# A change to a kernel

A Trainium2 kernel in Tile. Each change is traced through the code before it is run; then its result is given, and at the end why.

## The inputs

From the reference program:

~~~python
D_MODEL = 1024
BATCH = 1
SEQ = 1024
DEPTH = 1
D_CONV = 256
CONV_KERNEL = 31
NSA_HEADS = 8
NSA_KV_HEADS = 2
HEAD_DIM = 64
GQ = NSA_HEADS // NSA_KV_HEADS
D_NSA = NSA_HEADS * HEAD_DIM
RWKV_HEADS = 4
RWKV_HEAD_DIM = 64
D_RWKV = RWKV_HEADS * RWKV_HEAD_DIM
D_MIX = D_CONV + D_NSA + D_RWKV
CMP_BLOCK = 32
CMP_STRIDE = 16
SEL_BLOCK = 64
TOP_N = 16
WINDOW = 512
Q_BLOCK = 128
FORCE_BONUS = 1.0e4
DECAY_LORA = 32
AAA_LORA = 32
GATE_LORA = 64
RWKV_GN_EPS = 64e-5
D_FF = 2816
FFN_CONV = 3
RMS_EPS = 1e-6
LN_EPS = 1e-5
NEG_INF = -1e30
TINY = 1e-30
CONV_COLS = 2 * D_CONV
KV_COLS = NSA_KV_HEADS * HEAD_DIM
NSA_COLS = D_NSA + 6 * KV_COLS + 3 * NSA_HEADS
RWKV_COLS = 3 * D_RWKV + DECAY_LORA + AAA_LORA + GATE_LORA
IN_COLS = CONV_COLS + NSA_COLS + RWKV_COLS
kernel_name = "hybrid_conv_nsa_rwkv7_trunk"
_first_inputs = setup_inputs
_narrow_inputs = setup_inputs
~~~

The reference program's inputs, by name, type and shape:

~~~text
x: float32 [1, 1024, 1024]
w_in: float32 [1, 1024, 2712]
w_out: float32 [1, 1024, 1024]
norm_mix: float32 [1, 1024]
norm_ffn: float32 [1, 1024]
norm_final: float32 [1024]
conv_dw_w: float32 [1, 31, 256]
conv_dw_b: float32 [1, 256]
conv_ln_g: float32 [1, 256]
conv_ln_b: float32 [1, 256]
cmp_pe_k: float32 [1, 32, 64]
cmp_pe_v: float32 [1, 32, 64]
cmp_w1_k: float32 [1, 2048, 64]
cmp_w2_k: float32 [1, 64, 64]
cmp_w1_v: float32 [1, 2048, 64]
cmp_w2_v: float32 [1, 64, 64]
rwkv_mu: float32 [1, 896]
rwkv_w0: float32 [1, 256]
rwkv_w2: float32 [1, 32, 256]
rwkv_a0: float32 [1, 256]
rwkv_a2: float32 [1, 32, 256]
rwkv_g2: float32 [1, 64, 256]
rwkv_k_k: float32 [1, 256]
rwkv_k_a: float32 [1, 256]
rwkv_r_k: float32 [1, 4, 64]
rwkv_ln_g: float32 [1, 256]
rwkv_ln_b: float32 [1, 256]
ffn_w_gate: float32 [1, 1024, 2816]
ffn_w_up: float32 [1, 1024, 2816]
ffn_conv_w: float32 [1, 3, 2816]
ffn_conv_b: float32 [1, 2816]
ffn_w_down: float32 [1, 2816, 1024]
~~~

## The kernel

This version passes the check below. Parts that the changes do not touch are left out, as marked.

~~~python
from contextlib import ExitStack
import numpy as np
import concourse.bass as bass
import concourse.tile as tile
from concourse import mybir
from concourse.masks import make_identity
F32 = mybir.dt.float32
F32R = mybir.dt.float32r
I32 = mybir.dt.int32
AF = mybir.ActivationFunctionType
ALU = mybir.AluOpType
AX = mybir.AxisListType
PSUM = bass.MemoryType.PSUM
T = 1024
D = 1024
P = 128
class K:
    def __init__(self, tc, a, out, ctx, bufs=None):
        self.tc, self.nc, self.a, self.out, self.ctx = tc, tc.nc, a, out, ctx
        self.B = dict(b2=20, wraw=2, whi=2, wlo=2, t4=4, rraw=2, cy=2, hx=12, ev=3, cv=2, lora=2, rb=20, at=2, pr=7, rt=2,
                      QS=2, pp=6, q8=2, pT=5, xn=8, h2=14, graw=2, prod=4, ft=4, u=4, wr2=4, wfh=3, wfl=3, S=2, p1=2, om=6, grow=2, pre=2, ap=(), wf=("own", "wf", "om"), hd=("vector",) * 4, tq=((0, 1, 2, 3),), ttag=("tr", "rw"),
                      mm=3, tr=2, av=1, rw=2, mm1=2, tr1=2, pm=2, early="00 01", ga=2, gb=1, gc=1, y=16, r4=15, ta=3, tb=4, mid=2, de=dict(S3="gpsimd", T3="vector", T1="gpsimd", T2="gpsimd", T4="vector", S1="gpsimd", S2="gpsimd", S4="gpsimd"), order=(7, 6, 5, 4, 0, 3, 2, 1), sc=0, pk=1280, st="sync", last=5, sub="gpsimd",  steps="lora r0 S00 conv taps V00 S01 keys q C00 V01 r1a cmp0 r1b cmp1 r1c S10 C01 V10 S11 C10 V11 C11", both=0, cm="gpsimd", rpu=(), wo="vector", tap=(0, 31), vt="cv", vs="vector", va={1: (0, 1), 3: (2, 3), 5: (4, 5), 7: (6, 7)}, vq="sync", vl=1, vw=1, t1=("pm", "tr1"), into={6: (6, 2), 4: (4, 2), 3: (3, 1), 2: (2, 1), 1: (1, 1), 0: (0, 1)})
        self.B.update(bufs or {})
        P_ = lambda n, **k: ctx.enter_context(tc.tile_pool(name=n, **k))
        self.cst = P_("cst", bufs=1)
        self.sm = P_("sm", bufs=4)
        self.big = P_("big", bufs=1)
        self.mcp = tc.tile_pool(name="mc", bufs=1)
        self.mc = self.mcp.__enter__()
        self.dram = P_("dram", bufs=1, space=bass.MemoryType.DRAM)
        self.uid = 0
        self.st = getattr(tc.nc, self.B["st"])
        self.xp = self.psp = None
    def phase(self, name, psum=True, sb=True):
        if sb:
            if self.xp:
                self.xp.__exit__(None, None, None)
            if name == "o":
                self.B["ev"] = 1
                self.xo = self.ctx.enter_context(self.tc.tile_pool(name="xo", bufs=1, side="right", reuse_waits="tile"))
            if name == "4":
                self.x3p.__exit__(None, None, None)
                self.x3p = self.tc.tile_pool(name="x4l", bufs=1, side="left", reuse_waits="tile")
                self.x4 = self.x3p.__enter__()
            if name == "o":
                self.mcp.__exit__(None, None, None)
                self.x3p = self.tc.tile_pool(name="x3", bufs=1, side="left", reuse_waits="tile")
                self.x3 = self.x3p.__enter__()
            self.xp = self.tc.tile_pool(name="x" + name, bufs=1, side="right", reuse_waits="tile")
            self.x = self.xp.__enter__()
        if psum:
            if self.psp:
                self.psp.__exit__(None, None, None)
            if name == "1":
                self.psrp = self.tc.tile_pool(name="psr", bufs=1, space=PSUM, reuse_waits="tile")
                self.psr = self.psrp.__enter__()
            self.psp = self.tc.tile_pool(name="ps" + name, bufs=1, space=PSUM, reuse_waits="tile")
            self.ps = self.psp.__enter__()
    def end(self):
        self.xp.__exit__(None, None, None)
        self.x3p.__exit__(None, None, None)
        self.psp.__exit__(None, None, None)
        self.psrp.__exit__(None, None, None)
    def _t(self, pool, shape, dt, tag, name):
        self.uid += 1
        return pool.tile(list(shape), dt, tag=tag, bufs=self.B[tag], name=f"{name or tag}_{self.uid}")
    def b2(self, shape=(P, 512), dt=F32, name=None):
        return self._t(self.big, shape, dt, "b2", name)
    def wt(self, shape, tag, dt=F32):
        return self._t(self.big, shape, dt, tag, None)
    def t4(self, shape=(P, 1056), dt=F32, name=None):
        return self._t(self.x, shape, dt, "t4", name)
    def rb(self, shape=(P, 512), dt=F32, name=None):
        return self._t(self.big, shape, dt, "rb", name)
    def rt(self, name=None):
        return self._t(self.mc, [P, 512], F32, "rt", name)
    def xt(self, shape, tag, dt=F32, name=None):
        return self._t(self.x, shape, dt, tag, name)
    def bank(self, tag, shape=(P, 512)):
        return self._t(self.psr if tag == "rw" else self.ps, shape, F32, tag, None)
    def small(self, shape, tag, dt=F32, bufs=4):
        self.uid += 1
        return self.sm.tile(list(shape), dt, tag=tag, bufs=bufs, name=f"{tag}_{self.uid}")
    def rsqrt(self, y, x, shape):
        v = self.nc.vector
        t = self.small(shape, "rs_t" + str(shape[1]))
        ti = t.bitcast(I32)
        v.tensor_scalar(ti, x.bitcast(I32), 1, None, op0=ALU.logical_shift_right)
        v.tensor_scalar(y.bitcast(I32), ti, -1, 0x5F3759DF, op0=ALU.mult, op1=ALU.add)
        h = self.small(shape, "rs_h" + str(shape[1]))
        v.tensor_scalar(h, x, -0.5, None, op0=ALU.mult)
        for _ in range(3):
            if shape[1] == 1:
                v.tensor_scalar(t, y, y, h, op0=ALU.mult, op1=ALU.mult)
            else:
                v.tensor_tensor(t, y, y, op=ALU.mult)
                v.tensor_tensor(t, t, h, op=ALU.mult)
            v.scalar_tensor_tensor(y, t, 1.5, y, op0=ALU.add, op1=ALU.mult)
    def split(self, hi, lo, src, eng="vector"):
        self.nc.scalar.activation(hi, src, AF.Copy)
        getattr(self.nc, eng).tensor_tensor(lo, src, hi.bitcast(F32), op=ALU.subtract)
    def consts(self):
        nc = self.nc
        self.idn = self.cst.tile([P, P], F32, name="idn")
        make_identity(nc, self.idn)
        self.ones = self.cst.tile([P, P], F32, name="ones")
        nc.vector.memset(self.ones, 1.0)
    def columns(self, dst, rows, halves=None):
        nc = self.nc
        raw = self.xt([P, 512], "ev", name="par")[:, 0:P]
        n = 0
        for ap in rows:
            m = ap.shape[0]
            nc.sync.dma_start(raw[n:n + m], ap)
            n += m
        pt = self.bank("mm1")
        nc.tensor.transpose(pt[:, 0:n], raw[0:n], self.idn[0:n, 0:n])
        h = n if halves is None else halves
        nc.scalar.activation(dst[:, 0:h], pt[:, 0:h], AF.Copy)
        if h < n:
            nc.scalar.activation(dst[:, h:n], pt[:, h:n], AF.Copy, scale=0.5)
    def params(self):
        nc, a = self.nc, self.a
        r = lambda n: a[n][0].rearrange("(j p) -> j p", p=P)
        one = [("mu", r("rwkv_mu")), ("r_kk", r("rwkv_k_k")), ("r_rk", a["rwkv_r_k"][0].rearrange("(j h) d -> j (h d)", h=2)),
               ("r_g", r("rwkv_ln_g")), ("r_b", r("rwkv_ln_b")), ("cb", r("conv_dw_b"))]
        half = [("w0h", r("rwkv_w0")), ("a0h", r("rwkv_a0")), ("r_kah", r("rwkv_k_a")), ("clg", r("conv_ln_g")), ("clb", r("conv_ln_b")),
                ("cw", a["conv_dw_w"][0].rearrange("t (j p) -> (t j) p", p=P))]
        n1, n = (sum(ap.shape[0] for _, ap in x) for x in (one, one + half))
        t = self.mc.tile([P, n], F32, name="par")
        o = 0
        for name, ap in one + half:
            setattr(self, name, t[:, o:o + ap.shape[0]])
            o += ap.shape[0]
        self.columns(t, [ap for _, ap in one + half], n1)
        self.cw = self.cw.rearrange("p (t j) -> p j t", j=2)
        self.mu1 = self.mc.tile([P, 7], F32, name="mu1")
        nc.gpsimd.tensor_scalar(self.mu1, self.mu, -1.0, 1.0, op0=ALU.mult, op1=ALU.add)
        self.r_ka1 = self.mc.tile([P, 2], F32, name="r_ka1")
        nc.gpsimd.tensor_scalar(self.r_ka1, self.r_kah, -1.0, 1.0, op0=ALU.mult, op1=ALU.add)
        t = self.cst.tile([P, 96], F32, name="fpar")
        self.columns(t, [a["ffn_conv_w"][0].rearrange("t (j p) -> (t j) p", p=P), r("ffn_conv_b"), r("norm_ffn")])
        self.fw = t[:, 0:66].rearrange("p (t j) -> p t j", t=3)
        self.fb, self.g2 = t[:, 66:88], t[:, 88:96]
    def norm_tiles(self, xs, both=False):
        nc = self.nc
        n = len(xs)
        ss = self.small([P, n], f"nss{n}")
        for i, xt in enumerate(xs):
            if both and i % 2:
                junk = self.xt([P, 512], "ev", name="junk").bitcast(mybir.dt.bfloat16)
                nc.vector.tensor_tensor_reduce(junk, xt, xt, 1.0, 0.0, ALU.mult, ALU.add, ss[:, i:i + 1])
            else:
                junk = self.xt([P, 512], "ev", name="junk").bitcast(mybir.dt.bfloat16)
                nc.scalar.activation(junk, xt, AF.Square, accum_out=ss[:, i:i + 1])
        v = self.small([P, n], f"nv{n}")
        nc.vector.tensor_scalar(v, ss, 1.0 / D, 1e-6, op0=ALU.mult, op1=ALU.add)
        r = self.small([P, n], f"nr{n}")
        self.rsqrt(r, v, [P, n])
        for i, xt in enumerate(xs):
            nc.vector.tensor_scalar(xt, xt, r[:, i:i + 1], None, op0=ALU.mult)
    def T_tiles(self, name, other):
        pool, tag, n = other
        ts = [self._t(pool, [P, 512], F32R, tag, name) if i < n else self.b2(dt=F32R, name=name) for i in range(32)]
        return [[[ts[(1 - h) * 16 + x * 8 + k] for k in range(8)] for h in range(2)] for x in range(2)]
    def T_tiles_of(self, xs, t0, g, hT, tags):
        nc = self.nc
        half, n = t0 // 4, len(xs) * P
        x = slice(t0 % 4 * P, t0 % 4 * P + n)
        for k in range(8):
            pt = self.bank(tags[k % len(tags)])
            for i, xt in enumerate(xs):
                nc.tensor.transpose(pt[:, i * P:(i + 1) * P], xt[:, k * P:(k + 1) * P], self.idn)
            hi, lo = hT[0][half][k][:, x], hT[1][half][k][:, x]
            nc.scalar.activation(hi, pt[:, 0:n], AF.Copy, scale=g[:, k:k + 1])
            nc.vector.scalar_tensor_tensor(lo, pt[:, 0:n], g[:, k:k + 1], hi.bitcast(F32), op0=ALU.mult, op1=ALU.subtract)
    def wload(self, aps, n):
        nc = self.nc
        his, los = [], []
        for u in range(2):
            raw = self.wt([P, 4, n], "wraw")
            for i, ap in enumerate(aps):
                m = n // len(aps)
                nc.sync.dma_start(raw[:, :, i * m:i * m + m], ap[u * 512:u * 512 + 512].rearrange("(k p) m -> p k m", p=P))
            hi = self.wt([P, 4, n], "whi", F32R)
            lo = self.wt([P, 4, n], "wlo", F32R)
            self.split(hi, lo, raw)
            his += [hi[:, k, :] for k in range(4)]
            los += [lo[:, k, :] for k in range(4)]
        return his, los
    def mm3(self, out, pairs, first=True, last=True, more=False):
        n = len(pairs)
        mm = lambda l, r, **k: self.nc.tensor.matmul(out, l, r, skip_group_check=more, **k)
        for i, (lh, ll, rh, rl) in enumerate(pairs):
            mm(lh, rh, start=first and i == 0, stop=False)
            mm(lh, rl, start=False, stop=False)
            mm(ll, rh, start=False, stop=last and i == n - 1)
    def proj_T(self, cols, hT, consume, n=P, tag="mm1", halves=(0, 1)):
        hi, lo = self.wload(cols if isinstance(cols, list) else [cols], n)
        for half in halves:
            pt = self.bank(tag)
            self.mm3(pt[:n], [(hi[k], lo[k], hT[0][half][k], hT[1][half][k]) for k in range(8)])
            consume(half, pt)
    def conv_proj(self, hT):
        nc, w = self.nc, self.a["w_in"][0]
        self.cy = []
        for j in range(2):
            th = [self.xt([P, 512], "ev") for _ in range(2)]
            def cg(half, pt):
                nc.scalar.activation(th[half], pt, AF.Tanh, scale=0.5)
            self.proj_T(w[:, 256 + j * P:256 + (j + 1) * P], hT, cg)
            y = self.xt([P, 30 + T], "cy")
            nc.gpsimd.memset(y[:, 0:30], 0.0)
            def cu(half, pt):
                nc.vector.scalar_tensor_tensor(y[:, 30 + half * 512:542 + half * 512], th[half], 1.0, pt, op0=ALU.add, op1=ALU.mult)
            self.proj_T(w[:, j * P:(j + 1) * P], hT, cu)
            self.cy.append(y)
    def conv_rest(self):
        nc = self.nc
        acc = [self.t4(name="cacc")[:, 0:T] for _ in range(2)]
        for j in range(2):
            y, t = self.cy[j], acc[j]
            m = self.B["tap"][j]
            for d in range(31):
                w = self.cw[:, j, d:d + 1]
                if d >= m and d == 0:
                    nc.vector.tensor_scalar(t, y[:, 0:T], w, self.cb[:, j:j + 1], op0=ALU.mult, op1=ALU.add)
                elif d >= m:
                    nc.vector.scalar_tensor_tensor(t, y[:, d:d + T], w, t, op0=ALU.mult, op1=ALU.add)
                elif d == 0:
                    nc.gpsimd.tensor_scalar(t, y[:, 0:T], w, self.cb[:, j:j + 1], op0=ALU.mult, op1=ALU.add)
                else:
                    for o in (0, 512):
                        z = self.xt([P, 512], "cv", name="ctap")
                        nc.scalar.activation(z, y[:, o + d:o + d + 512], AF.Copy, scale=w)
                        nc.gpsimd.tensor_tensor(t[:, o:o + 512], t[:, o:o + 512], z, op=ALU.add)
        for half in range(2):
            sl = slice(half * 512, half * 512 + 512)
            pm = self.bank("tr1")
# ... lines 240 to 256 left out
            for i in range(4):
                nc.vector.tensor_scalar(dg[:, i * P:(i + 1) * P], self.idn, r[:, i:i + 1], None, op0=ALU.mult)
            pr = self.bank("tr1")
            nc.tensor.matmul(pr, self.ones, dg, start=True, stop=True)
# ... lines 261 to 268 left out
    def rwkv_params(self):
        nc, a = self.nc, self.a
        self.lw_w = self.mc.tile([P, 256], F32, name="lw_w")
# ... lines 272 to 274 left out
        self.bones = self.mc.tile([P, P], F32, name="bones")
# ... lines 276 to 278 left out
        self.rH = [self.mc.tile([P, P], F32, name=f"rH{i}") for i in range(2)]
        for t in self.rH:
            nc.gpsimd.memset(t, 0.0)
        self.sN = self.mc.tile([P, 1024], F32, name="sN")
        self.sT, self.sI, self.sTT = (self.mc.tile([P, 32, 8], F32, name=n) for n in ("sT", "sI", "sTT"))
        self.sx = self.mc.tile([P, 80], F32, name="sx")
        self.DF = self.mc.tile([P, 16, 32], F32, name="DF")
# ... lines 286 to 289 left out
        self.rst = self.mc.tile([P, 512], F32, name="rst")
        nc.gpsimd.memset(self.rst, 1.0)
        nc.gpsimd.memset(self.rst.rearrange("p (c t) -> p c t", t=64)[:, :, 0:1], 0.0)
        self.gmask = self.mc.tile([P, P], F32, name="gmask")
# ... lines 294 to 317 left out
    def rwkv_lora(self, hT):
        nc, w = self.nc, self.a["w_in"][0]
        self.L = [self._t(self.mc, [P, 512], F32, "lora", None) for _ in range(2)]
        self.rw_shift(w[:, 2584:2712], hT, 6, [[(L, slice(0, 512))] for L in self.L])
        for L in self.L:
            nc.scalar.activation(L[0:32], L[0:32], AF.Tanh)
            nc.scalar.activation(L[64:128], L[64:128], AF.Tanh, scale=0.5)
            nc.vector.tensor_scalar(L[64:128], L[64:128], 0.5, 0.5, op0=ALU.mult, op1=ALU.add)
    def rwkv_proj(self, j, hT, which=(0, 1, 2)):
        w = self.a["w_in"][0]
        c0 = 1816 + j * P
        for x, c, m in [((0, 256, 2), (1, 0, 0), (2, 512, 4))[i] for i in which]:
            ts = [self.xt([P, 512], "ev", name="rkv") for _ in range(2)]
            self.rw_shift(w[:, c0 + c:c0 + c + 128], hT, m + j, [[(t, slice(0, 512))] for t in ts])
            for h in range(2):
                self.st.dma_start(self.rd[j][h][x], ts[h])
    def rwkv_prep(self, j, h):
# ... lines 335 to 344 left out
        L = self.L[h]
# ... lines 346 to 371 left out
        v.tensor_copy(u.PC, c3(Pt)[:, :, 63])
        kk = lw
        e.tensor_scalar(kk, rk, self.r_kk[:, js], None, op0=ALU.mult)
        sq = cum
        s.activation(sq, kk, AF.Square)
        pn = self.bank(tp)
        for i in range(4):
# ... lines 379 to 386 left out
        for i in range(4):
            pe.transpose(pb[:, i * P:i * P + P], rx[:, i * P:i * P + P], self.idn)
        tt(kk, kk, pb, op=ALU.mult)
        k2 = cum
        e.tensor_scalar(k2, tha, self.r_kah[:, js], self.r_ka1[:, js], op0=ALU.mult, op1=ALU.add)
        et(k2, k2, rk, op=ALU.mult)
        e.tensor_scalar(tha, tha, 0.5, 0.5, op0=ALU.mult, op1=ALU.add)
        for q in range(2):
            sl = slice(q * 256, q * 256 + 256)
            al = VAc[q][:, :, 1, :]
            v.scalar_tensor_tensor(al[:, :, 1:64], c3(kk[:, sl])[:, :, 1:64], -1.0, c3(Pt[:, sl])[:, :, 0:63], op0=ALU.mult, op1=ALU.mult)
            v.tensor_scalar(al[:, :, 0], c3(kk[:, sl])[:, :, 0], -1.0, None, op0=ALU.mult)
        u.r = self.rb([P, 8, 64], name="rP")
        u.AT = self._t(self.mc, [P, 8, 64], F32, "at", "AT")
        et(u.r, c3(rr), c3(Pt), op=ALU.mult)
        et(kk, kk, tha, op=ALU.mult)
        u.BK = []
        for q in range(2):
            sl = slice(q * 256, q * 256 + 256)
            BK = self.rb([P, 4, 2, 64], name="BK")
            et(BK[:, :, 0, :], c3(k2[:, sl]), c3(Pi[:, sl]), op=ALU.mult)
            et(BK[:, :, 1, :], c3(kk[:, sl]), c3(Pi[:, sl]), op=ALU.mult)
            u.BK.append(BK)
        v.scalar_tensor_tensor(k2, rr, self.r_rk[:, js], k2, op0=ALU.mult, op1=ALU.mult)
# ... lines 411 to 417 left out
    def rwkv_mats(self, u):
        nc = self.nc
        v, s, pe = nc.vector, nc.scalar, nc.tensor
        dn = self.dram.tile([32, 32, 32], F32, name=f"dn{u.j}{u.h}")
        u.dt = self.dram.tile([16, 32, 4, 8], F32, name=f"dt{u.j}{u.h}")
        u.dtt = self.dram.tile([32, 8, 4, 32], F32, name=f"dtt{u.j}{u.h}")
# ... lines 424 to 440 left out
        N = self.sN.rearrange("p (a b) -> p a b", b=32)
# ... lines 442 to 444 left out
        for q in range(2):
            VA = self.rb([P, 4, P], name="VA")
            KB = self.rb([P, 4, P], name="KB")
            BK = u.BK[q].rearrange("p c a t -> p c (a t)")
            v.tensor_tensor(BK, BK, u.PC[:, q * 4:q * 4 + 4].unsqueeze(2).to_broadcast([P, 4, P]), op=ALU.mult)
            for dst in (VA, KB):
                pt = self.bank(u.tp)
                for c in range(4):
                    x = u.VAc[q][:, c].rearrange("p a t -> p (a t)") if dst is VA else BK[:, c, :]
                    pe.transpose(pt[:, c * P:c * P + P], x, self.idn)
                s.activation(dst.rearrange("p c x -> p (c x)"), pt, AF.Copy)
            u.VA.append(VA)
# ... lines 457 to 471 left out
    def rwkv_solve(self, u):
        nc = self.nc
        s, pe = nc.scalar, nc.tensor
        TT = self.sN.rearrange("p (a b) -> p a b", b=64)
        DF = self.DF
# ... lines 477 to 481 left out
        pt = self.bank("rw")
# ... lines 483 to 486 left out
        pt = self.bank("rw")
# ... lines 488 to 497 left out
        for hp in range(2):
            x = slice(hp * 64, hp * 64 + 64)
            W = self.rt(name="W")
# ... lines 501 to 509 left out
    def rwkv_chain(self, u):
# ... lines 511 to 515 left out
        H = self.H
        py = self.bank("rw")
        for c in range(8):
            VA, KB = u.VA[c // 4][:, c % 4, :], u.KB[c // 4][:, c % 4, :]
# ... lines 520 to 542 left out
            H = None if last else Hn
# ... lines 544 to 546 left out
        v.tensor_reduce(m, y3(py), op=ALU.add, axis=AX.X)
        v.tensor_scalar(m, m, 1.0 / 64, None, op0=ALU.mult)
        yc = self.rt(name="gyc")
        v.tensor_tensor(y3(yc), y3(py), m.unsqueeze(2).to_broadcast([P, 8, 64]), op=ALU.subtract)
# ... lines 551 to 558 left out
        pt = self.bank("rw")
        for i in range(4):
            pe.transpose(pt[:, i * P:i * P + P], yc[:, i * P:i * P + P], self.idn)
        z = self.rt(name="gz")
        s.activation(z, pt, AF.Identity, scale=self.r_g[:, j:j + 1], bias=self.r_b[:, j:j + 1])
# ... lines 564 to 568 left out
    def attn_params(self):
        nc, a = self.nc, self.a
        self.cval = self.mc.tile([P, 1], F32, name="cval")
        nc.gpsimd.memset(self.cval, 1.0)
        nc.gpsimd.affine_select(out=self.cval, in_=self.cval, pattern=[[0, 1]], compare_op=ALU.is_ge, fill=0.0, base=-31, channel_multiplier=1)
        self.w2 = []
        for n in "kv":
            t = self.mc.tile([64, 64], F32, name="w2" + n)
            nc.sync.dma_start(t, a["cmp_w2_" + n][0])
            nc.gpsimd.tensor_scalar(t, t, 0.5, None, op0=ALU.mult)
            self.w2.append(t)
    def attn_masks(self):
        nc = self.nc
        def mask(shape, name, sels):
            t = self.x.tile(shape, F32, name=name)
            nc.gpsimd.memset(t, 0.0)
            for pat, base, cm in sels:
                nc.gpsimd.affine_select(out=t, in_=t, pattern=pat, compare_op=ALU.is_ge, fill=1e30, base=base, channel_multiplier=cm)
            return t
        for n in ("kcmp", "vcmp", "gates", "cval"):
            src = getattr(self, n)
            t = self.x.tile(list(src.shape), F32, name=n + "2")
# ... lines 591 to 595 left out
    def attn_keys(self, hT):
        nc, w = self.nc, self.a["w_in"][0]
        self.kd = self.dram.tile([2, 2, P, T], F32, name="kd")
        for b, c0 in enumerate((1280, 1536)):
            def c(half, pt):
                sl = slice(half * 512, half * 512 + 512)
                hi, lo = self.xt([P, 512], "ev", F32R), self.xt([P, 512], "ev", F32R)
                nc.scalar.activation(hi, pt, AF.Copy)
                nc.vector.tensor_tensor(lo, pt, hi.bitcast(F32), op=ALU.subtract)
                self.st.dma_start(self.kd[b, 0, :, sl], hi.bitcast(F32))
                self.st.dma_start(self.kd[b, 1, :, sl], lo.bitcast(F32))
            self.proj_T(w[:, c0:c0 + P], hT, c)
# ... lines 608 to 611 left out
        self.V = [None] * 4
# ... lines 613 to 624 left out
    def attn_cmp(self, hT, ns=(0, 1)):
# ... lines 626 to 628 left out
        if 0 in ns:
            self.kcmp, self.vcmp = (self.mc.tile([P, P], F32, name=n) for n in ("kcmp", "vcmp"))
            nc.gpsimd.memset(self.kcmp, 0.0)
            self.par = self.small([P, 2], "par", bufs=1)
            v.tensor_reduce(self.par, self.idn.rearrange("p (a b) -> p b a", b=2), op=ALU.add, axis=AX.X)
        par = self.par
        for n in ns:
# ... lines 636 to 638 left out
            KC = self.t4([P, 8, 130], name="KC")
# ... lines 640 to 649 left out
            def c(half, pt):
                for g in range(2):
                    src = pt[g * 64:g * 64 + 64].rearrange("p (m l q) -> p q l m", l=8, q=2)
                    for q in range(2):
                        s.activation(KC[q * 64:q * 64 + 64, :, g * 64 + half * 32:g * 64 + half * 32 + 32], src[:, q], AF.Copy)
# ... lines 655 to 661 left out
            v.tensor_tensor(pc, pt[0:64, 128:129], tb[:, 129:130], op=ALU.add)
            g2 = lambda t, o: t[0:64, 0:128].rearrange("p (g m) -> p g m", g=2)[:, :, o:o + 63]
            v.scalar_tensor_tensor(hx[:, 0:63].rearrange("p m g -> p g m"), g2(pt, 0), pc, g2(tb, 1), op0=ALU.add, op1=ALU.add)
            u = self.small([64, 64, 2], "hu", bufs=2)
            v.tensor_tensor(u, hx, hx, op=ALU.mult)
            v.tensor_scalar(u, u, 0.044715, 1.0, op0=ALU.mult, op1=ALU.add)
            v.tensor_tensor(u, u, hx, op=ALU.mult)
            s.activation(u, u, AF.Tanh, scale=float(np.sqrt(2 / np.pi)))
            v.scalar_tensor_tensor(hx, u, 1.0, hx, op0=ALU.add, op1=ALU.mult)
            pt = self.bank("tr1")
            if n:
                pe.matmul(pt[:, 0:64], hx.rearrange("p m g -> p (m g)"), self.w2[n], start=True, stop=True)
                for g in range(2):
                    s.activation(self.vcmp[:, g * 64:g * 64 + 64], pt[:, 0:64], AF.Copy, scale=par[:, g:g + 1])
            else:
                for g in range(2):
                    x = slice(g * 64, g * 64 + 64)
                    pe.matmul(pt[x, 0:64], self.w2[n], hx[:, :, g], start=True, stop=True)
                    s.activation(self.kcmp[x].rearrange("p (m g) -> p m g", g=2)[:, :, g], pt[x, 0:64], AF.Copy)
    def attn_vals_load(self):
        nc, w = self.nc, self.a["w_in"][0]
        self.wv = []
        for k in range(8):
            raw = self.rb([P, 280], name="wv")
            rows = w[k * P:k * P + P]
            e = getattr(nc, self.B["vq"])
            e.dma_start(raw[:, 0:128], rows[:, 1408:1536])
            e.dma_start(raw[:, 128:280], rows[:, 1664:1816])
            self.wv.append(raw)
    def attn_vals(self, hT):
        nc, w = self.nc, self.a["w_in"][0]
        self.vd = self.dram.tile([T, 256], F32, name="vd")
        self.gates = self.mc.tile([P, 8, 24], F32, name="gates")
        self.wvs = []
        for raw in self.wv:
            hi = self.rb([P, 280], F32R, name="wvh")
            lo = self.rb([P, 280], F32R, name="wvl")
            self.split(hi, lo, raw, self.B["vs"])
            self.wvs.append((hi, lo))
    def attn_vals_tile(self, i, hT):
        nc = self.nc
        h, x = i // 4, slice(i % 4 * P, i % 4 * P + P)
        pt = self.bank("mm1")
        self.mm3(pt[:, 0:280], [(hT[0][h][k][:, x], hT[1][h][k][:, x], *self.wvs[k]) for k in range(8)])
        t = self.xt([P, 512], self.B["vt"], name="v")[:, 0:256]
        nc.scalar.activation(t, pt[:, 0:256], AF.Copy)
        nc.scalar.activation(self.gates[:, i, :], pt[:, 256:280], AF.Tanh, scale=0.5)
        self.st.dma_start(self.vd[i * P:i * P + P, :], t)
        if i == 7:
            nc.vector.tensor_scalar(self.gates, self.gates, 0.5, 0.5, op0=ALU.mult, op1=ALU.add)
    def attn_q(self, hT):
        nc, w = self.nc, self.a["w_in"][0]
        self.qd = self.dram.tile([3, P, 4, T], F32, name="qd")
        for j in range(4):
            def c(half, pt):
                x = slice(half * 512, half * 512 + 512)
                t = self.xt([P, 512], "ev", name="q")
                nc.scalar.activation(t, pt, AF.Copy, scale=-0.125)
                hi, lo = self.xt([P, 512], "ev", F32R), self.xt([P, 512], "ev", F32R)
                self.split(hi, lo, t)
                for n, z in enumerate((t, hi.bitcast(F32), lo.bitcast(F32))):
                    self.st.dma_start(self.qd[n, :, j, x], z)
            self.proj_T([w[:, 512 + g * 256 + j * 64:576 + g * 256 + j * 64] for g in range(2)], hT, c)
    def attn_tile(self, i):
        nc = self.nc
        v, s, pe = nc.vector, nc.scalar, nc.tensor
        q8 = self.xt([P, 4, P], "q8")
        nc.sync.dma_start(q8, self.qd[0, :, :, i * P:i * P + P])
        QS = self.xt([P, 4, 2, P], "QS", F32R)
        for g in range(2):
            x, y = slice(g * 64, g * 64 + 64), slice(64 - g * 64, 128 - g * 64)
            nc.sync.dma_start(QS[x, :, g, :].bitcast(F32), self.qd[1, x, :, i * P:i * P + P])
            nc.sync.dma_start(QS[y, :, g, :].bitcast(F32), self.qd[2, x, :, i * P:i * P + P])
        gt = self.gates[:, i, :].rearrange("p (h b) -> p h b", b=3)
        nv = 8 * i + 8
        n2 = 2 * nv
        pt = self.bank("mm")
        for r in range(4):
            pe.matmul(pt[:, r * n2:r * n2 + n2], q8[:, r, :], self.kcmp[:, 0:n2], start=True, stop=True)
        av = self.bank("av")
        C = self.xt([P, 512], "pT", name="cmp")[:, 0:4 * n2]
        C4 = C.rearrange("p (r n g) -> p r n g", r=4, g=2)
        each = lambda t: t.rearrange("p (r g) -> p r g", g=2).unsqueeze(2).to_broadcast([P, 4, nv, 2])
        v.tensor_tensor(C4, pt[:, 0:4 * n2].rearrange("p (r n g) -> p r n g", r=4, g=2),
                        self.mcmp[:, 56 - 8 * i:56 - 8 * i + nv].unsqueeze(1).unsqueeze(3).to_broadcast([P, 4, nv, 2]), op=ALU.add)
        m = self.small([P, 8], "cmx")
        v.tensor_reduce(m, C4.rearrange("p r n g -> p r g n"), op=ALU.min, axis=AX.X)
        cm = getattr(nc, self.B["cm"])
        cm.tensor_tensor(C4, C4, each(m), op=ALU.subtract)
        s.activation(C, C, AF.Exp, scale=-1.0)
        sm = self.small([P, 8], "csm")
        v.tensor_reduce(sm, C4.rearrange("p r n g -> p r g n"), op=ALU.add, axis=AX.X)
        v.reciprocal(sm, sm)
        v.tensor_tensor(sm.rearrange("p (r g) -> p g r", g=2), sm.rearrange("p (r g) -> p g r", g=2), gt[:, :, 0].rearrange("p (g r) -> p g r", g=2), op=ALU.mult)
        if i == 0:
            v.tensor_scalar(sm, sm, self.cval, None, op0=ALU.mult)
        cm.tensor_tensor(C4, C4, each(sm), op=ALU.mult)
        def cmp_av():
            pt = self.bank("tr")
            for r in range(4):
                pe.transpose(pt[0:n2, r * P:r * P + P], C[:, r * n2:r * n2 + n2], self.idn)
            ct = self.xt([P, 512], "pT")
            s.activation(ct[0:n2], pt[0:n2], AF.Copy)
            pe.matmul(av, self.vcmp[0:n2], ct[0:n2], start=False, stop=False)
        k1 = (i + 1) * P
        first = [True, True]
        for br, lo_k, M, vo in ((2, max(0, k1 - 640), self.mwin, 128), (1, 0, self.msel, 0)):
            W = k1 - lo_k
            KH, KL = self.KH[br - 1], self.KL[br - 1]
            pcs = [(a, b) for a, b in ((lo_k, min(k1, 512)), (max(lo_k, 512), k1)) if a < b]
            npc = len(pcs)
            def mask(ka, kb):
                e = 640 - (k1 - kb)
                return M[:, e - (kb - ka):e] if br == 2 or kb == k1 else M[:, 0:kb - ka]
            for r in range(4):
                mx = self.small([P, 2, npc], f"mx{npc}", bufs=6)
                sm = self.small([P, 2], "sm", bufs=6)
                if 2 * W <= self.B["pk"]:
                    Pt = self.xt([P, 2, W], "pp")
                    Ps = [Pt[:, g, :] for g in range(2)]
                else:
                    Ps = [self.xt([P, W], "pp") for _ in range(2)]
                for c, (ka, kb) in enumerate(pcs):
                    hf, n = ka // 512, max(kb - ka, 256)
                    o = min(ka % 512, 512 - n)
                    ks = slice(o, o + n)
                    pts = [self.bank("mm") for _ in range(2)]
                    for g in range(2):
                        pe.matmul(pts[g][:, 0:n], QS[:, r, g, :], KH[g][hf][:, ks], start=True, stop=False)
                        pe.matmul(pts[g][:, 0:n], QS[:, r, g, :], KL[g][hf][:, ks], start=False, stop=True)
                    o = ka % 512 - o
                    for g in range(2):
                        v.tensor_tensor_reduce(Ps[g][:, ka - lo_k:kb - lo_k], pts[g][:, o:o + kb - ka], mask(ka, kb), 1.0, 3.4e38,
                                               ALU.add, ALU.min, mx[:, g, c:c + 1])
                nm = mx[:, :, 0]
                if npc > 1:
                    nm = self.small([P, 2], "nm", bufs=6)
                    v.tensor_tensor(nm, mx[:, :, 0], mx[:, :, 1], op=ALU.min)
                for g in range(2):
                    s.activation(Ps[g], Ps[g], AF.Exp, bias=nm[:, g:g + 1], scale=-1.0, accum_out=sm[:, g:g + 1])
                v.reciprocal(sm, sm)
                v.tensor_tensor(sm, sm, gt[:, r:8:4, br], op=ALU.mult)
                for g in range(2):
                    if g < self.B["sc"]:
                        s.activation(Ps[g], Ps[g], AF.Copy, scale=sm[:, g:g + 1])
                    else:
                        v.tensor_scalar(Ps[g], Ps[g], sm[:, g:g + 1], None, op0=ALU.mult)
                for k4 in range(0, W // P, 4):
                    pTs = []
                    for k2 in range(k4, min(k4 + 4, W // P), 2):
                        kts = range(k2, min(k2 + 2, W // P))
                        pt = self.bank("tr")
                        for kt in kts:
                            for g in range(2):
                                o = (kt - k2) * 256 + g * P
                                pe.transpose(pt[:, o:o + P], Ps[g][:, kt * P:kt * P + P], self.idn)
                        pT = self.xt([P, 512], "pT")
                        n = len(kts) * 256
                        s.activation(pT[:, 0:n], pt[:, 0:n], AF.Copy)
                        pTs += [(kt, pT, (kt - k2) * 256) for kt in kts]
                    for kt, pT, o in pTs:
                        kk = lo_k // P + kt
                        for g in range(2):
                            pe.matmul(av[g * 64:g * 64 + 64, r * P:r * P + P], self.V[kk // 2][:, kk % 2, vo + g * 64:vo + g * 64 + 64],
                                          pT[:, o + g * P:o + g * P + P], start=first[g], stop=br == 1 and r == 3 and kt == W // P - 1)
                            first[g] = False
            if br == 2:
                cmp_av()
        mf = self.xt([P, 512], "pT", name="mix")
        s.activation(mf, av, AF.Copy)
        self.st.dma_start(self.md[:, 4:8, i * P:i * P + P], mf.rearrange("p (r q) -> p r q", q=P))
    def wout_load(self):
        nc = self.nc
        self.wo = [[None, None] for _ in range(8)]
        n = 0
        for k, r in enumerate((0, 128, 768, 896, 256, 320, 384, 448)):
            for dh in range(2):
                raw = self.wt([P, 512], "wraw")
                cs = slice(dh * 512, dh * 512 + 512)
                if k < 4:
                    nc.sync.dma_start(raw, self.a["w_out"][0][r:r + P, cs])
                else:
                    for g in range(2):
                        nc.sync.dma_start(raw[g * 64:g * 64 + 64], self.a["w_out"][0][r + g * 256:r + g * 256 + 64, cs])
                n += 1
                if n == 16:
                    hi, lo = (self.wt([P, 512], t, F32R) for t in ("whi", "wlo"))
                else:
                    f = self.rb if n <= self.B["rb"] // 2 else self.b2
                    hi, lo = f(dt=F32R, name="woh"), f(dt=F32R, name="wol")
                self.split(hi, lo, raw, self.B["wo"])
                self.wo[k][dh] = hi, lo
    def out_tile(self, i):
        nc = self.nc
        x = slice(i * P, i * P + P)
        ms = []
        for u in range(2):
            mf, mh, ml = (self._t(self.x3, [P, 4, P], dt, "om", "mix") for dt in (F32, F32R, F32R))
            nc.sync.dma_start(mf, self.md[:, u * 4:u * 4 + 4, x])
            self.split(mh, ml, mf)
            ms += [(mh[:, k, :], ml[:, k, :]) for k in range(4)]
        xt = self.xt([P, T], "xn")
        nc.sync.dma_start(xt, self.a["x"][0, x])
        ss = self.small([P, 2], "oss", bufs=6)
        for dh in range(2):
            z = xt[:, dh * 512:dh * 512 + 512]
            pt = self.bank("rw")
            self.mm3(pt, [(*ms[k], *self.wo[k][dh]) for k in range(8)])
            nc.vector.tensor_tensor(z, pt, z, op=ALU.add)
            junk = self.xt([P, 256], "ev", name="junk").bitcast(mybir.dt.bfloat16)
            nc.scalar.activation(junk, z, AF.Square, accum_out=ss[:, dh:dh + 1])
        self.st.dma_start(self.xd[x], xt)
        return xt, ss
    def h_parts(self, name):
        ts = []
        for _ in range(8):
            n = self.nh
            self.nh += 1
            if n < self.B["h2"]:
                t = self._t(self.xo, [P, 512], F32R, "h2", name)
            elif n < 34:
                t = self.b2(dt=F32R, name=name)
            elif n < 54:
                t = self.rb(dt=F32R, name=name)
            else:
                t = self._t(self.x3, [P, 512], F32R, "om", name)
            ts.append(t)
        return ts[0:4], ts[4:8]
    def h_evac(self, part, src, i0, tags=("tr",)):
        nc = self.nc
        n = len(src) * P
        x = slice(i0 * P, i0 * P + n)
        for k in range(4):
            pt = self.bank(tags[k % len(tags)])
            for i, t in enumerate(src):
                nc.tensor.transpose(pt[:, i * P:(i + 1) * P], t[:, k * P:(k + 1) * P], self.idn)
            hi, lo = part[0][k][:, x], part[1][k][:, x]
            nc.scalar.activation(hi, pt[:, 0:n], AF.Copy)
            nc.vector.tensor_tensor(lo, pt[:, 0:n], hi.bitcast(F32), op=ALU.subtract)
    def h_diffs(self, i, xa, xb):
        e = getattr(self.nc, self.B["hd"][i])
        k1, k2 = slice(0, 512), slice(512, 1024)
        e.tensor_tensor(xb[:, k1], xa[:, k1], xb[:, k1], op=ALU.subtract)
        e.tensor_tensor(xa[:, k1], xa[:, k2], xa[:, k1], op=ALU.subtract)
        e.tensor_tensor(xa[:, k2], xa[:, k2], xb[:, k1], op=ALU.subtract)
        e.tensor_tensor(xb[:, k2], xb[:, k2], xa[:, k2], op=ALU.subtract)
    def ffn_up(self, H):
        nc, a = self.nc, self.a
        v, s, gp = nc.vector, nc.scalar, nc.gpsimd
        self.pd = [[self.dram.tile([P, 512], F32, name=f"pd{ft}{h}") for h in range(2)] for ft in range(22)]
        for ft in range(22):
            c = slice(ft * P, ft * P + P)
            f1 = slice(ft, ft + 1)
            x3 = lambda n, dt=F32: self._t(self.x3, [P, 4, P], dt, n, None)
            up1, up2, g1, g2 = self.wt([P, 4, P], "wraw"), self.wt([P, 4, P], "wraw"), x3("wr2"), x3("wr2")
            for t, w, r in ((up1, "up", 0), (up2, "up", 512), (g1, "gate", 0), (g2, "gate", 512)):
                nc.sync.dma_start(t, a["ffn_w_" + w][0][r:r + 512, c].rearrange("(k p) m -> p k m", p=P))
            def prod(bank, raw, part, first=False):
                w = self.B["wf"][(self.nw if ft >= self.B["pre"] else self.nw % 2) % len(self.B["wf"])]
                self.nw += 1
                if w == "om":
                    hi, lo = x3("om", F32R), x3("om", F32R)
                elif w == "wf":
                    hi, lo = x3("wfh", F32R), x3("wfl", F32R)
                else:
                    hi, lo = self.wt([P, 4, P], "whi", F32R), self.wt([P, 4, P], "wlo", F32R)
                self.split(hi, lo, raw)
                self.mm3(bank, [(hi[:, k, :], lo[:, k, :], part[0][k], part[1][k]) for k in range(4)], first, True, not first)
            def diff(x, y, op=ALU.subtract):
                t = x3("S")
                gp.tensor_tensor(t, x, y, op=op)
                return t
            A, Bk, C = self.bank("ga"), self.bank("gb"), self.bank("gc")
            u = lambda: self.xt([P, 512], "u")
            def add(x, y, z):
                v.tensor_tensor(x, y, z, op=ALU.add)
            prod(A, up1, H["B11"], True)
            p1 = x3("p1").rearrange("p k m -> p (k m)")
            s.activation(p1, A, AF.Copy)
            S1 = diff(g1, g2, ALU.add)
            S2 = diff(S1, up1)
            S3 = diff(up1, g1)
            S4 = diff(up2, S2)
            g = self.xt([P, 2 + T], "graw")
            gp.memset(g[:, 0:2], 0.0)
            sil = [None, None]
            def gate(half):
                o = half * 512
                t = self.xt([P, 512], "ft")
                s.activation(t, g[:, o + 2:o + 514], AF.Identity, scale=self.fw[:, 2, f1], bias=self.fb[:, f1])
                v.scalar_tensor_tensor(t, g[:, o + 1:o + 513], self.fw[:, 1, f1], t, op0=ALU.mult, op1=ALU.add)
                v.scalar_tensor_tensor(t, g[:, o:o + 512], self.fw[:, 0, f1], t, op0=ALU.mult, op1=ALU.add)
                s.activation(t, t, AF.Silu)
                sil[half] = t
            def out(half, val):
                p = self.xt([P, 512], "prod")
                v.tensor_tensor(p, val, sil[half], op=ALU.mult)
                self.st.dma_start(self.pd[ft][half], p)
            if ft < self.B["pre"]:
                prod(A, up2, H["B21"])
                prod(C, S1, H["T1"], True)
            prod(Bk, S2, H["T2"], True)
            u2 = u()
            add(u2, Bk, p1)
            if ft >= self.B["pre"]:
                prod(C, S1, H["T1"], True)
            prod(Bk, S3, H["T3"])
            u3 = u()
            add(u3, Bk, p1)
            if ft >= self.B["pre"]:
                prod(A, up2, H["B21"])
            add(g[:, 2:514], C, u3)
            gate(0)
            prod(Bk, g2, H["T4"])
            add(g[:, 514:1026], Bk, p1)
            gate(1)
            out(1, A)
            prod(C, S4, H["B22"])
            add(u2, C, u2)
            out(0, u2)
    def ffn_down(self):
        nc, a = self.nc, self.a
        v, s = nc.vector, nc.scalar
        F = 11
        W = a["ffn_w_down"][0]
# ... lines 987 to 989 left out
        def A(t, m, k, f):
            nc.sync.dma_start(t, self.pd[k * F + f][1 - m])
            return t
        def Bw(t, k, n, f):
            nc.sync.dma_start(t, W[(k * F + f) * P:(k * F + f) * P + P, n * 512:n * 512 + 512])
            return t
        def e(key, x, y, z, op=ALU.subtract):
            getattr(nc, self.B["de"][key]).tensor_tensor(x, y, z, op=op)
            return x
# ... lines 999 to 1002 left out
        def g1(f):
            a11[f] = A(self.b2() if f < 10 else x4("r4"), 0, 0, f)
            b11[f] = Bw(self.b2() if f < 10 else x4("r4"), 0, 0, f)
            return a11[f], b11[f]
        def g7(f):
            a21[f] = A(x4("r4"), 1, 0, f)
            b12[f] = Bw(self.rb(), 0, 1, f)
            b22[f] = Bw(self.rb() if f < 9 else x4("r4"), 1, 1, f)
            e("S3", a11[f], a11[f], a21[f])
            return a11[f], e("T3", x4("tb"), b22[f], b12[f])
        def g2(f):
            e("T1", b11[f], b12[f], b11[f])
            e("T2", b12[f], b22[f], b11[f])
            return A(x4("ta"), 0, 1, f), Bw(x4("tb"), 1, 0, f)
        def g4(f):
            t = Bw(x4("tb"), 1, 0, f)
            e("T4", t, t, b12[f])
            a22 = A(x4("ta"), 1, 1, f)
            e("S1", a21[f], a21[f], a22, ALU.add)
            e("S2", a11[f], a22, a11[f])
            return a22, t
        def g6(f):
            return a11[f], b12[f]
        def g6b(f):
            e("S4", a11[f], A(x4("ta"), 0, 1, f), a11[f])
        def g5(f):
            return a21[f], b11[f]
        def g3(f):
            return a11[f], b22[f]
        h2 = lambda: self._t(self.xo, [P, 512], F32R, "h2", "sp")
        def run(banks, get, first, late, done, after=None, lt=h2):
            pend = []
            def mm(tt, f, q):
                x = slice(tt * P, tt * P + P)
                self.mm3(banks[tt], [(q[0][:, x], q[1][:, x], q[2], q[3])], first and f == 0, f == F - 1, not first)
# ... lines 1038 to 1053 left out
        X = [self.bank(t) for t in ("rw", "rw", "tr", "tr")]
        Y = [self.bank(t) for t in ("ga", "ga", "gb", "gc")]
        s1, s7, s4, y1 = ([None] * 4 for _ in range(4))
        ss = self.cst.tile([P, 8, 2], F32, name="fss")
        L, LL = self.B["last"], self.B["mid"]
        def res(t, m, tt, n):
            x = wt("wraw")
            i = (1 - m) * 4 + tt
            nc.sync.dma_start(x, self.xd[i * P:i * P + P, n * 512:n * 512 + 512])
            nc.gpsimd.tensor_tensor(t, t, x, op=ALU.add)
        def square(t, m, tt, n):
            s.activation(wt("whi"), t, AF.Square, accum_out=ss[:, m * 4 + tt, n:n + 1])
        def d1(tt):
            s1[tt] = x4r("y")
            s.activation(s1[tt], X[tt], AF.Copy)
        def d7(tt):
            s7[tt] = x4r("y")
            v.tensor_tensor(s7[tt], Y[tt], s1[tt], op=ALU.add)
            res(s7[tt], 1, tt, 1)
        def d2(tt):
            y1[tt] = x4r("y")
            s.activation(y1[tt], X[tt], AF.Copy)
            res(y1[tt], 0, tt, 0)
            square(y1[tt], 0, tt, 0)
            nc.gpsimd.tensor_tensor(y1[tt], y1[tt], gf[0], op=ALU.mult)
        def d4(tt):
            s4[tt] = x4r("y")
            v.tensor_tensor(s4[tt], Y[tt], s1[tt], op=ALU.add)
            res(s4[tt], 1, tt, 0)
            res(s1[tt], 0, tt, 1)
        def d6(tt):
            v.tensor_tensor(s4[tt], Z[tt], s4[tt], op=ALU.add)
            square(s4[tt], 1, tt, 0)
            nc.gpsimd.tensor_tensor(s4[tt], s4[tt], gf[0], op=ALU.mult)
# ... lines 1088 to 1105 left out
        def d5(tt):
            v.tensor_tensor(s7[tt], Z[tt], s7[tt], op=ALU.add)
            square(s7[tt], 1, tt, 1)
            end(1, tt, (s4, s7))
        def d3(tt):
            v.tensor_tensor(s1[tt], Z[tt], s1[tt], op=ALU.add)
            square(s1[tt], 0, tt, 1)
            end(0, tt, (y1, s1))
# ... lines 1114 to 1118 left out
        Z = [self.bank(t) for t in ("rw", "rw", "tr", "tr")]
# ... lines 1120 to 1122 left out
    def build(self):
        order = self.B["order"]
        nc, a = self.nc, self.a
        self.phase("1")
        self.consts()
        self.md = self.dram.tile([P, 8, T], F32, name="md")
        self.xd = self.dram.tile([T, D], F32, name="xd")
        self.rd = [[[self.dram.tile([P, 512], F32, name=f"rd{j}{h}{x}") for x in range(3)] for h in range(2)] for j in range(2)]
        g1 = self.mc.tile([P, 8], F32, name="g1")
# ... lines 1132 to 1154 left out
        def start(j, h):
            with self.tc.high_priority(offset=100000):
                us[j, h] = self.rwkv_prep(j, h)
                self.rwkv_mats(us[j, h])
        def solve(j, h):
            with self.tc.high_priority(offset=100000):
                self.rwkv_solve(us[j, h])
        def chain(j, h):
            with self.tc.high_priority(offset=100000):
                self.rwkv_chain(us[j, h])
# ... lines 1165 to 1175 left out
        self.attn_load()
        for i in order:
            self.attn_tile(i)
        self.wout_load()
# ... lines 1180 to 1184 left out
        H = {n: self.h_parts(n) for n in ("B11", "B21", "B22")}
# ... lines 1186 to 1225 left out
_INS = ['x', 'w_in', 'w_out', 'norm_mix', 'norm_ffn', 'norm_final', 'conv_dw_w', 'conv_dw_b', 'conv_ln_g', 'conv_ln_b', 'cmp_pe_k', 'cmp_pe_v', 'cmp_w1_k', 'cmp_w2_k', 'cmp_w1_v', 'cmp_w2_v', 'rwkv_mu', 'rwkv_w0', 'rwkv_w2', 'rwkv_a0', 'rwkv_a2', 'rwkv_g2', 'rwkv_k_k', 'rwkv_k_a', 'rwkv_r_k', 'rwkv_ln_g', 'rwkv_ln_b', 'ffn_w_gate', 'ffn_w_up', 'ffn_conv_w', 'ffn_conv_b', 'ffn_w_down']
_BUFS = dict()
def kernel(**inputs):
# ... lines 1229 to 1232 left out
    for name in _INS:
        arr = np.ascontiguousarray(inputs[name])
        arrays[f"in_{name}_dram"] = arr
        aps[name] = nc.dram_tensor(f"in_{name}_dram", arr.shape, mybir.dt.from_np(arr.dtype), kind="ExternalInput").ap()
    out = nc.dram_tensor("out_0_dram", (1, T, D), F32, kind="ExternalOutput").ap()
# ... lines 1238 to 1243 left out
~~~

## The check

Each version is built for the chip and then run in the instruction-level simulator with its race detector on. The run must end, and the outputs must be finite and agree with the reference within bounds. A version can fail by a data race, a semaphore race, a deadlock, NaN or inf, wrong values, a read of memory that it has not written, or a refusal by the build. The simulator fills memory that was never written with NaN and refuses most reads of bytes that still belong to an earlier tile. Tile gives a tile its slot at its first write; tiles of one tag take their slots in the order in which the code first writes them, while other ready work may be reordered; a deadlock over slots is found when the kernel is built.

## Change 1, to the kernel above

~~~diff
--- before.py
+++ after.py
@@ -81,6 +81,9 @@
     def small(self, shape, tag, dt=F32, bufs=4):
         self.uid += 1
         return self.sm.tile(list(shape), dt, tag=tag, bufs=bufs, name=f"{tag}_{self.uid}")
+    def behind(self, later, sooner):
+        self.tc.add_manual_dep(sooner.ins if hasattr(sooner, "ins") else sooner, (later.ins if hasattr(later, "ins") else later).name,
+                               mybir.DependencyInfo(mybir.DependencyClass.NoSync, mybir.DependencyReason.DATA), reason="order")
     def rsqrt(self, y, x, shape):
         v = self.nc.vector
         t = self.small(shape, "rs_t" + str(shape[1]))
@@ -814,7 +817,7 @@
                         for kt in kts:
                             for g in range(2):
                                 o = (kt - k2) * 256 + g * P
-                                pe.transpose(pt[:, o:o + P], Ps[g][:, kt * P:kt * P + P], self.idn)
+                                tr = pe.transpose(pt[:, o:o + P], Ps[g][:, kt * P:kt * P + P], self.idn)
                         pT = self.xt([P, 512], "pT")
                         n = len(kts) * 256
                         s.activation(pT[:, 0:n], pt[:, 0:n], AF.Copy)
@@ -822,9 +825,11 @@
                     for kt, pT, o in pTs:
                         kk = lo_k // P + kt
                         for g in range(2):
-                            pe.matmul(av[g * 64:g * 64 + 64, r * P:r * P + P], self.V[kk // 2][:, kk % 2, vo + g * 64:vo + g * 64 + 64],
+                            m = pe.matmul(av[g * 64:g * 64 + 64, r * P:r * P + P], self.V[kk // 2][:, kk % 2, vo + g * 64:vo + g * 64 + 64],
                                           pT[:, o + g * P:o + g * P + P], start=first[g], stop=br == 1 and r == 3 and kt == W // P - 1)
                             first[g] = False
+                            if (kt, g) == (k4, 0):
+                                self.behind(m, tr)
             if br == 2:
                 cmp_av()
         mf = self.xt([P, 512], "pT", name="mix")
~~~

### Trace

1. Hunks in order.
 - Hunk 1 adds method `behind(later, sooner)`, which calls `self.tc.add_manual_dep` with the `sooner` instruction, the `later` name, and a `NoSync`/`DATA` info. No buffers are touched.
 - Hunk 2 keeps the return of `pe.transpose` as `tr` (tag `tr` banks, no operand change).
 - Hunk 3 keeps the return of the `av` matmul as `m`, and for `(kt, g) == (k4, 0)` calls `self.behind(m, tr)`. Operands, flags, tags and shapes are unchanged.

2. Names and types. `mybir` is imported, so `mybir.DependencyInfo` and `mybir.DependencyClass.NoSync` resolve in the documented form. Builder calls give back an object (`.then_inc` is chained on them), and `hasattr(..., "ins")` covers both a wrapper and a bare instruction. `m` also named the `cmx` tile. Its uses are the `tensor_reduce` and `each(m)`, both executed before the branch loop, and `cmp_av` captures `C`, `n2` and `av`, not `m`. The rebinding closes harmlessly.

3. Which instructions are joined? The order begins with i = 7, so k1 = 1024. For br 2, lo_k = 384, W = 640 and W//P = 5.
 - Trip k4 = 0: k2 = 0 gives kts 0,1; k2 = 2 gives kts 2,3. The last `tr` is kt = 3, g = 1. The first entry of `pTs` is kt = 0, so m is the matmul at kt = 0, g = 0.
 - Trip k4 = 4: k2 = 4, kts = {4}; `tr` is kt = 4, g = 1, and m is kt = 4, g = 0.
 - br 1: W = 1024, trips k4 = 0 and 4, each with two pairs.
 - Last tiles: i = 1 has W = 256, one trip and one pair; i = 0, which comes earlier in the order, has W = 128, kts = {0}.
 `tr` is always set in the same trip before m is created, so no stale `tr` from an earlier r or tile is used.

4. Which way does the edge run? The documented signature is `tc.add_manual_dep(from_inst, to_inst.name, ...)`, an edge that enforces an ordering. The call passes `sooner` as from and `later` as to, giving transpose then matmul. Were the sense reversed, i = 0 would cycle: m reads `pT`, the copy writes it from `pt`, and `tr` writes `pt`. The wording of an edge from one instruction to another, and the helper's deliberate swap of its arguments, agree with the forward reading. This is not wholly closed by any printed line, so some risk remains.

5. Can the forward edge close a cycle through slots? Tag `tr` has 2 banks, `pT` has 5 slots. In trip k4 = 0 of i = 7, br 2, C holds one `pT` slot until `cmp_av`, leaving four.
 - Pair 1 transposes into one bank, and its copy takes a `pT` slot.
 - Pair 2 takes the other bank, free once an earlier pair's copy has run.
 - m now waits for pair 2's last transpose. That transpose needs only `Ps` and a bank; it does not need pair 2's `pT` slot.
 - The earlier copy that frees its bank may need a `pT` slot, released by matmuls of earlier trips, whose own edges go to still earlier transposes.
 Could pair 1's `pT` be needed by pair 2's transpose? No: at most two tiles of the trip are open, plus C, which makes three of five. Every edge runs forward in written order, and slots of a tag are taken in that order, so no cycle forms.

6. The `cmp_av` step: its four transposes take a `tr` bank after all br 2 matmuls in the code, and `ct` takes a `pT` slot. No `behind` edge touches it. The first br 1 `tr` waits at most for the copy into `ct`, whose slot comes from finished br 2 matmuls. Closed.

7. Accumulation in `av`. m at r = 0, k4 = 0 of br 2 carries `start=True` for g = 0. Could delaying it let another write to that bank go first and then lose its bits? The g = 1 matmul is on partitions 64 to 127, other quadrants; the Trainium skill's PSUM page says `first_mm` clears only the bank's written quadrants. The kt = 1, g = 0 matmul overlaps m's own region and stays behind it. The r = 1 g = 0 write is to other columns of the same bank, and same-bank TensorE pairs keep queue order under the dependency tracker. So the clearing still comes first.

8. Synchronisation. Both ends are on TensorE, so a `NoSync` edge needs no semaphore. RAW on `pT` and WAR on the banks remain tracked as data dependencies. No wait is removed, so neither a data race nor a semaphore race is introduced. The TensorE page states that matmuls start and complete in program order, which a transpose is too.

9. Weighing. Operands, arithmetic and storage are identical; only the scheduling order on one engine is narrowed to agree with written order. The riskiest piece is the direction of the edge, where a reversed meaning would give a build deadlock. The forward call `add_manual_dep(sooner, later.name)` against the documented from/to signature supports a pass.

Verdict before the run: it passes the check (chance of passing: 80 in 100).

### Result

The version deadlocked.

~~~text
DeadlockException: Deadlock detected!
Tile QS_1077_5619 (needed by I-5620, InstDMACopy from kernel.py::736) is waiting for a slot of tag 'QS' of pool 'x2' (bufs=2); all of that tag's slots are held by QS_809_4541, QS_943_5088.
Tile q8_1202_6120 (needed by I-6121, InstDMACopy from kernel.py::732) is waiting for a slot of tag 'q8' of pool 'x2' (bufs=2); all of that tag's slots are held by q8_1076_5617, q8_942_5086.
Tile tr_839_4653 (needed by I-4654, InstMatmult from kernel.py::820) is waiting for a slot of tag 'tr' of pool 'ps2' (bufs=2); all of that tag's slots are held by tr_827_4612, tr_837_4646.
Tile pp_892_4869 (needed by I-4877, InstCustomDveAnt from kernel.py::797) is waiting for a slot of tag 'pp' of pool 'x2' (bufs=6); all of that tag's slots are held by pp_817_4565, pp_831_4621, pp_845_4677, pp_859_4733, pp_875_4797, pp_876_4798.
Tile mm_897_4880 (needed by I-4883, InstMatmult from kernel.py::793) is waiting for a slot of tag 'mm' of pool 'ps2' (bufs=3); all of that tag's slots are held by mm_894_4871, mm_895_4872, mm_896_4879.
Tile woh_1651_7817 (needed by I-7819, InstActivation from kernel.py::103) is waiting for a slot of tag 'b2' of pool 'big' (bufs=20); all of that tag's slots are held by KH_788_4483, KH_789_4486, KH_792_4495, KH_793_4498, KH_798_4511, KH_799_4514, KH_802_4523, KH_803_4526, KL_790_4489, KL_791_4492, KL_794_4501, KL_795_4504, KL_800_4517, KL_801_4520, KL_804_4529, KL_805_4532, V_796_4507, V_797_4509, V_806_4535, V_807_4537.
Tile wraw_1656_7828 (needed by I-7829, InstDMACopy from kernel.py::850) is waiting for a slot of tag 'wraw' of pool 'big' (bufs=2); all of that tag's slots are held by wraw_1650_7814, wraw_1653_7821.
Tile wr2_1962_9259 (needed by I-9263, InstDMACopy from kernel.py::923) is waiting for a slot of tag 'wr2' of pool 'x3' (bufs=4); all of that tag's slots are held by wr2_1896_8943, wr2_1897_8944, wr2_1929_9101, wr2_1930_9102.
[cut]
~~~

## Trying a fix

Step 4 weighed a reversed edge and rejected it; the message fits only that sense. `tr_839_4653` waits while `tr_827_4612` and `tr_837_4646` hold both banks. Counted from `QS_809_4541` (i = 7), 827 is r = 0, br 2, trip k4 = 4, the lone kt = 4; 837 and 839 are r = 1's first pairs. `behind` passes `sooner` first, so the last transpose into 827 waits for `m`, which reads the `pT` copied from 827: a cycle. 837's copy cannot take its `pT` before 827's copy, so its bank stays held too. Trip k4 = 0 survives because its `m` reads the first pair, its gated transpose fills the second. The repair must make `m` the waiting instruction. Swapping inside `behind` keeps the call. The list is cut.

~~~diff
--- before.py
+++ after.py
@@ -83,5 +83,5 @@
         return self.sm.tile(list(shape), dt, tag=tag, bufs=bufs, name=f"{tag}_{self.uid}")
     def behind(self, later, sooner):
-        self.tc.add_manual_dep(sooner.ins if hasattr(sooner, "ins") else sooner, (later.ins if hasattr(later, "ins") else later).name,
+        self.tc.add_manual_dep(later.ins if hasattr(later, "ins") else later, (sooner.ins if hasattr(sooner, "ins") else sooner).name,
                                mybir.DependencyInfo(mybir.DependencyClass.NoSync, mybir.DependencyReason.DATA), reason="order")
     def rsqrt(self, y, x, shape):
~~~

With `m` waiting for `tr`, every added edge points back to an instruction written earlier, so the lone-pair cycle disappears. A trip holds at most two `pT` tiles beside the one under `C`, three of five, and its two `tr` banks are freed by copies that precede `m` or need no result of it. Operands and flags are unchanged. The remaining risk is a further scheduling conflict hidden by this stop; it weighs little. Chance of passing: 92 in 100.

The patched version passed the check.

The pass bears out the argument order: with the operands swapped, the build completes and the check passes, though the patched version was not run on a chip. The patch cures the fault and keeps the ordering that `behind` names. It gives up no part of the change. In a lone-pair trip the edge adds nothing, since `m` already waits through the copy into `pT`. No second place needs mending.

## Why change 1 failed

The deciding rule is that `add_manual_dep` makes the instruction passed first wait for the one named second. It comes from the two runs taken together, since swapping those operands is all that the patch does. Before the change, the transposes into a bank waited for no matmul that reads the copy of that same bank, so bank, copy and `pT` formed a chain with an open end.

On a chip. The build stops while the instructions are being ordered, so no program exists and nothing reaches a chip.

The trace in hindsight. Step 4 went wrong. It took `add_manual_dep(from_inst, to_inst.name, ...)` as from before to, and treated the "helper's deliberate swap of its arguments" as support, though that swap was the line under test. The printed signature does not say which end waits. The step admitted this, yet steps 5, 6 and 9 rested on the forward reading; step 6 took the br 2 matmuls as finished, which the circle prevents.

Step 4 tested the reverse reading only on i = 0. Step 3 had already written the trip "k2 = 4, kts = {4}" of i = 7, so the same test would have found the circle in the first tile.

Step 5's claim that no cycle forms, and step 9's that the change only narrows the order to agree with written order, hold for the patched version alone. Step 7 needs the r = 0 and r = 1 matmuls to stay in written order; the point did not decide the result.

To carry over. When a change adds a manual ordering edge, establish which argument waits before trusting the helper's name, and trace both directions through the smallest trip, here a single key tile, where the two instructions are joined by a bank, a copy and a `pT`.
